# A change to a kernel

A Trainium2 kernel in raw Bass. Each change is traced through the code before it is run; then its result is given, and at the end why.

## The inputs

From the reference program:

~~~python
D_MODEL = 1024
BATCH = 1
SEQ = 256
DEPTH = 1
ATTN_HEADS = 8
ATTN_HD = 64
ATTN_WIDTH = ATTN_HEADS * ATTN_HD
DILATED_PATTERNS = ((128, 1), (512, 4), (2048, 16))
ATTN_BLOCK = 128
DN_HEADS = 4
DN_KD = 128
DN_VD = 128
DN_QK_WIDTH = DN_HEADS * DN_KD
DN_V_WIDTH = DN_HEADS * DN_VD
DN_CONV_DIM = 2 * DN_QK_WIDTH + DN_V_WIDTH
CONV_K = 4
DN_CHUNK = 64
D_MIX = ATTN_WIDTH + DN_V_WIDTH
IN_SPLITS = (ATTN_WIDTH, 2 * ATTN_WIDTH, 3 * ATTN_WIDTH,
             3 * ATTN_WIDTH + DN_CONV_DIM,
             3 * ATTN_WIDTH + DN_CONV_DIM + DN_V_WIDTH,
             3 * ATTN_WIDTH + DN_CONV_DIM + DN_V_WIDTH + DN_HEADS)
IN_COLS = 3 * ATTN_WIDTH + DN_CONV_DIM + DN_V_WIDTH + 2 * DN_HEADS
N_EXPERTS = 32
TOP_K = 4
D_EXPERT = 1024
SWIGLU_LIMIT = 7.0
SWIGLU_ALPHA = 1.702
MOE_BLOCK = 128
NORM_EPS = 1e-6
DEPTH_2 = 2
CHUNK = 64
Q_BLOCK = 128
A_HEADS = 8
A_HEAD_DIM = 64
A_WIDTH = A_HEADS * A_HEAD_DIM
IDX_HEADS = 8
IDX_DIM = 64
TOPK_MAX = 256
B_HEADS = 8
B_V = 64
def setup_inputs(seed=0):
    out = dict(first_inputs(seed))
    for name, value in second_inputs(seed + 1).items():
        if name != "x":
            out[name + "_2"] = value
    return out
def setup_inputs(seed=0):
    import zlib
    import numpy as np
    out = dict(_drawn_inputs(seed))
    spreads = {}
    factors = {'b_router': 3.273,
     'b1': 5.229,
     'b2': 7.308,
     'rel_bias_2': 3.538,
     'a_q_norm_2': 8.0,
     'a_k_norm_2': 8.0,
     'b_cq_norm_2': 8.0,
     'b_ckv_norm_2': 8.0,
     'b_q_norm_2': 8.0,
     'b_k_norm_2': 8.0,
     'b_gate_2': 8.0,
     'conv_b_2': 4.269}
    for name, (base, spread) in spreads.items():
        noise = np.random.default_rng([zlib.crc32(name.encode()), seed]).standard_normal(out[name].shape)
        drawn = base * np.exp(spread * noise) if base else spread * noise
        out[name] = __import__('jax').numpy.asarray(drawn.astype(out[name].dtype))
    for name, factor in factors.items():
        out[name] = (out[name] * factor).astype(out[name].dtype)
    return out
~~~

## The kernel

This version passes the check below. Parts that the changes do not touch are left out, as marked.

~~~python
from contextlib import ExitStack
import numpy as np
import concourse.bass as bass
from concourse import mybir
F32 = mybir.dt.float32
BF16 = mybir.dt.bfloat16
I32 = mybir.dt.int32
ALU = mybir.AluOpType
ACT = mybir.ActivationFunctionType
AX_X = mybir.AxisListType.X
P = 128
T = 256
TT = T // P
D = 1024
KT = D // P
CH = 512
# ... lines 17 to 40 left out
REL = 2 * T
# ... lines 42 to 46 left out
        self.bank, self.nth, self.at, self.used, self.n = [], [], {}, [0] * 8, 0
    def add(self, name, count):
        self.at[name] = len(self.bank)
        for _ in range(count):
            b = self.n % 8
            self.n += 1
            self.bank.append(b)
            self.nth.append(self.used[b])
            self.used[b] += 1
# ... lines 56 to 58 left out
def first_plan():
    p = Plan()
    for name, n in (("hT", 4), ("ag0", 1), ("ad0", 1), ("qk", 4), ("convT", 1), ("rel", 1), ("dq", 6), ("v", 2), ("z", 2), ("ab", 1),
                    ("s0", 2), ("s1", 4), ("ag1", 1), ("ad1", 4), ("t0", 2), ("o0", 1), ("t1", 4), ("o1", 1),
                    ("tm", 6), ("gc", 1), ("row", 2), ("ag2", 1), ("ad2", 4), ("fm", 4), ("kk", 2), ("kq", 2), ("aT", 2),
                    ("p2", 4), ("p4", 2), ("zz", 4), ("xx", 4)):
# ... lines 65 to 70 left out
                    ("ev", 1), ("r3T", 1), ("ovc", 1), ("gT", 1)):
        p.add(name, n)
    return p
def layer_plan():
    p = Plan()
    for name, n in (("hT", 4), ("cv", 1), ("qi", 2), ("m1", 2), ("m2", 2), ("kiT", 1), ("ix0", 2), ("ix1", 4),
# ... lines 77 to 83 stand in the diff
def constants():
    p = np.arange(P)[:, None]
    f = np.arange(P)[None, :]
    s = np.arange(T)[None, :]
    parts = {}
    parts["ident"] = (p == f)
# ... lines 90 to 96 left out
        L = 8 << lv
        parts[f"low{lv}"] = (p // (2 * L) == f // (2 * L)) & ((f // L) % 2 == 1) & ((p // L) % 2 == 0)
    for qt in range(TT):
# ... lines 100 to 105 left out
    half = ROPE // 2
# ... lines 107 to 129 left out
class Banks:
    def __init__(self, plan, banks, full, free, base=None, lap=None):
# ... lines 132 to 139 left out
    def bank(self, name, i=0):
        return self.banks[self.plan(name, i)[0]]
    def room(self, name, i=0):
        b, n = self.count(name, i)
        return self.e[b], n
    def full(self, name, i=0):
        return self.f[self.plan(name, i)[0]]
    def ready(self, name, i=0):
        b, n = self.count(name, i)
        return self.f[b], n + 1
    def free(self, name, i=0):
        return self.e[self.plan(name, i)[0]]
    def taken(self, name, i=0):
        b, n = self.count(name, i)
        return self.e[b], n + 1
# ... lines 155 to 164 left out
def split(ap, n):
    return ap.rearrange("p (a b) -> p a b", a=n)
# ... lines 167 to 195 left out
LFLAGS = [
    "in", "in_ffn",
    "vdone",
    "x_new",
    "ss", "ms", "rs", "h_new",
    "ixa",
    "st_in", "st",
# ... lines 203 to 209 stand in the diff
]
def build_program(nc, A, consts, out):
    table_np, CW = constants()
    NCON = table_np.shape[1]
    J, JL = first_plan(), layer_plan()
    ctx = ExitStack()
    with ctx:
# ... lines 217 to 223 left out
        hbuf = sb("hbuf", TT * D)
# ... lines 225 to 234 left out
        scratch = nc.dram_tensor("bias_rows", (P, 8, REL), F32, kind="Internal").ap()
        S = {n: sem("s_" + n) for n in FLAGS}
        M = {n: sem("moe_" + n) for n in MFLAGS}
        L = {n: sem("layer_" + n) for n in LFLAGS}
        over_in = [sem(f"over_in{s}") for s in range(RING)]
        full = [sem(f"bank_full{b}") for b in range(8)]
        free = [sem(f"bank_free{b}") for b in range(8)]
        slot_in = [sem(f"slot_in{s}") for s in range(RING)]
        B = Banks(J, banks, full, free)
# ... lines 244 to 253 left out
        def area(at, n):
            return arena[:, at:at + n]
# ... lines 256 to 264 left out
        ab = split(tiny(16), TT)
# ... lines 266 to 268 left out
        amax, den = [tiny(8), tiny(8)], [tiny(8), tiny(8)]
# ... lines 270 to 288 left out
        PT = hTbuf[:]
# ... lines 290 to 323 left out
        def modulate(v, then, sh, nw, job, count, deal=whole, held=whole):
# ... lines 325 to 330 left out
                    ins = v.scalar_tensor_tensor(out=hp, in0=xp, scalar=rs[:, tt:tt + 1], in1=sp_, op0=ALU.mult, op1=ALU.mult)
                then(ins)
            for tt in range(TT):
                for hp, sp_ in zip(held(h[:, tt, :]), deal(shift)):
                    ins = v.tensor_tensor(hp, hp, sp_, ALU.add)
# ... lines 336 to 341 stand in the diff
            for i in range(4):
                j = 4 * g + i
                pe.matmul(rows[32 * i:32 * i + 32, :], ident[0:12, j:j + 1].to_broadcast([12, 32]), badr[0:12, :],
                          start=True, stop=False)
            for a in range(4):
# ... lines 347 to 352 left out
            ins.then_inc(B.full(f"ag{g}"), 1)
        def ada_t(pe, g):
            ada_rows_t(pe, g)
            for due in B.all_taken((f"ag{g}", 1), room=(f"ad{g}", 0)):
                pe.wait_ge(*due)
            for i in range(4):
                if i:
                    pe.wait_ge(*B.room(f"ad{g}", i))
                pe.matmul(B.bank(f"ad{g}", i)[:], ident[:, 32 * i:32 * i + 1].to_broadcast([P, P]), ada_rows, start=True,
                          stop=True).then_inc(B.full(f"ad{g}", i), 1)
        def ada_rows_s(act, g):
            act.wait_ge(*B.ready(f"ag{g}"))
            act.activation(ada_rows, B.bank(f"ag{g}")[:], ACT.Copy).then_inc(B.free(f"ag{g}"), 1)
# ... lines 366 to 372 left out
        def soften_v(v, then, B, S, jobs, qt, scale, mask, buf, amax, bias=None):
            nk = P * (qt + 1)
            nh = CH // nk
            p4 = split(buf, 8)
            for j in range(8 // nh):
                v.wait_ge(*B.ready(jobs[0], j))
                hs = slice(j * nh, (j + 1) * nh)
                add = bias[:, hs, :] if bias is not None else mask.unsqueeze(1).to_broadcast([P, nh, nk])
                ins = v.tensor_tensor(p4[:, hs, :], split(B.bank(jobs[0], j)[:], nh), add, ALU.add)
                ins.then_inc(B.free(jobs[0], j), 1)
            for due in B.all_taken((jobs[0], 8 // nh)):
                v.wait_ge(*due)
            if bias is not None:
                then(v.tensor_tensor(p4, p4, mask.unsqueeze(1).to_broadcast([P, 8, nk]), ALU.add))
            then(v.tensor_reduce(amax, p4, AX_X, ALU.max))
            v.tensor_scalar(amax, amax, -scale, None, ALU.mult).then_inc(S["attn_m"], 1)
        def count_v(v, then, S, qt, call, times, buf, den):
            nk = P * (qt + 1)
            p4 = split(buf, 8)
            v.wait_ge(S["attn_e"], call + 1)
            then(v.tensor_tensor(p4, p4, times.unsqueeze(1).to_broadcast([P, 8, nk]), ALU.mult))
            v.tensor_reduce(den, p4, AX_X, ALU.add).then_inc(S["attn_p"], 1)
        def result_v(v, then, B, S, jobs, call, dst, den, flag="attn_e"):
            v.wait_ge(S[flag], call + 1)
            then(v.reciprocal(den, den))
            v.wait_ge(*B.ready(jobs[2]))
            v.tensor_tensor(dst.rearrange("p (a b e) -> p b a e", a=4, b=2),
# ... lines 400 to 405 stand in the diff
            for hd in range(8):
                ins = act.activation(p4[:, hd, :], p4[:, hd, :], ACT.Exp, bias=amax[:, hd:hd + 1], scale=scale,
                                     accum_out=den[:, hd:hd + 1])
            ins.then_inc(S["attn_e"], 1)
        def turned_s(act, B, jobs, qt, PT):
            for j in range(2 * (qt + 1)):
                act.wait_ge(*B.ready(jobs[1], j))
                act.activation(PT[:, j * CH:(j + 1) * CH], B.bank(jobs[1], j)[:], ACT.Copy).then_inc(B.free(jobs[1], j), 1)
        def scores_t(pe, B, jobs, qt, ready, q, k):
            nk = P * (qt + 1)
            nh = CH // nk
            for due in B.all_taken(*ready, room=(jobs[0], 0)):
                pe.wait_ge(*due)
            for j in range(8 // nh):
                if j:
                    pe.wait_ge(*B.room(jobs[0], j))
                for i in range(nh):
                    hd = head(j * nh + i)
# ... lines 424 to 429 stand in the diff
                pe.wait_ge(*B.room(jobs[1], j))
                for i in range(4):
                    blk = 4 * j + i
# ... lines 433 to 447 stand in the diff
            ins.then_inc(S["ss"], 1)
        def out_of_psum(act, name, n, dst):
            for j in range(n):
                act.wait_ge(*B.ready(name, j))
                act.activation(dst(j), B.bank(name, j)[:], ACT.Copy).then_inc(B.free(name, j), 1)
        def to_features(pe, B, name, src, kts=KT):
            for j in range((kts + 1) // 2):
                pe.wait_ge(*B.room(name, j))
                for k in range(2 * j, min(2 * j + 2, kts)):
                    for tt in range(TT):
                        at = (k - 2 * j) * T + tt * P
                        ins = pe.transpose(B.bank(name, j)[:, at:at + P], src(k, tt), ident)
                ins.then_inc(B.full(name, j), 1)
# ... lines 461 to 464 left out
        def feature_major(pe, B, name, j, w, first, turned=None):
            pe.wait_ge(*B.room(name, j))
            for i in range(2):
                for k in range(KT):
                    if turned and i == 0 and k % 2 == 0:
                        pe.wait_ge(*B.taken(turned, k // 2))
                    ins = pe.matmul(B.bank(name, j)[:, i * T:(i + 1) * T], w[:, k, (first + i) * P:(first + i + 1) * P],
                                    hT[:, k, :], start=(k == 0), stop=(k == KT - 1))
            ins.then_inc(B.full(name, j), 1)
        def token_major(pe, B, name, j, xs, ws, kts, width=CH, turned=None):
            pe.wait_ge(*B.room(name, j))
            for k in range(kts):
                if turned and k % 2 == 0:
                    pe.wait_ge(*B.taken(turned, k // 2))
                ins = pe.matmul(B.bank(name, j)[:, 0:width], xs(k), ws(k), start=(k == 0), stop=(k == kts - 1))
            ins.then_inc(B.full(name, j), 1)
# ... lines 481 to 502 left out
        XJOBS = (0, 2, 1, 3)
# ... lines 504 to 511 left out
        def delta_v(v, then):
            v.wait_ge(*B.taken("ab"))
# ... lines 514 to 521 left out
            v.reciprocal(beta, sp_b).then_inc(S["gb"], 1)
# ... lines 523 to 531 left out
            v.tensor_tensor(Kt, Kt, qk_r[:, 8:16].unsqueeze(2).to_broadcast([P, 8, P]), ALU.mult).then_inc(S["kqn"], 1)
# ... lines 533 to 607 left out
        def delta_s(act):
            act.wait_ge(*B.taken("ab"))
# ... lines 610 to 615 left out
            for j in range(6):
                act.wait_ge(*B.ready("tm", j))
                act.activation(tile4((Qt, Kt, Vt)[j // 2], j % 2), b4("tm", j), ACT.Copy).then_inc(B.free("tm", j), 1)
# ... lines 619 to 625 left out
            for j in range(4):
                act.wait_ge(*B.ready("fm", j))
                act.activation(tile4((QTn, KTn)[j // 2], j % 2), b4("fm", j), ACT.Copy).then_inc(B.free("fm", j), 1)
            for nm, dst in (("aT", (AT,)), ("p2", (P2, P2T)), ("p4", (P4,))):
                for j in range(2 * len(dst)):
                    act.wait_ge(*B.ready(nm, j))
                    act.activation(tile4(dst[j // 2], j % 2), b4(nm, j), ACT.Copy).then_inc(B.free(nm, j), 1)
            for lv in range(4):
                for j in range(2):
                    act.wait_ge(*B.ready(f"bx{lv}", j))
                    act.activation(tile4(T1, j), b4(f"bx{lv}", j), ACT.Copy).then_inc(B.free(f"bx{lv}", j), 1)
            for nm, dst in (("u0", tile4(Vnew, 0)), ("u1", tile4(Vnew, 1)), ("wT", WT), ("st", St)):
                act.wait_ge(*B.ready(nm))
                act.activation(dst, b4(nm), ACT.Copy).then_inc(B.free(nm), 1)
        def delta_t(pe):
            def four(name, i, one, tt):
                pe.wait_ge(*B.room(name, i))
                for hd in range(4):
                    ins = one(b4(name, i)[:, hd, :], 4 * tt + hd)
                ins.then_inc(B.full(name, i), 1)
# ... lines 646 to 654 left out
            pe.wait_ge(*B.room("gc"))
# ... lines 656 to 658 left out
            pe.matmul(gb[:, 8:12], c("ones"), gdec[:, 0, :], start=True, stop=True).then_inc(B.full("gc"), 1)
# ... lines 660 to 682 left out
            def updates(name, jobs, rhs, before):
                for n, j in enumerate(jobs):
                    if (name, n) == ("xx", 0):
                        for i in range(2):
                            pe.wait_ge(*B.taken("p4", i))
# ... lines 688 to 693 left out
            for lv in range(4):
# ... lines 695 to 700 left out
                jobs = XJOBS if lv < 3 else XJOBS[1::2]
# ... lines 702 to 806 left out
            v.tensor_scalar(hot, c("blk", NB3), posc, flagc, ALU.is_equal, ALU.mult).then_inc(S["ov_hot"], 1)
# ... lines 808 to 970 left out
        def moe_t(pe):
# ... lines 972 to 988 left out
            pe.matmul(bk[:, NE:2 * NE], c("ones"), sel[:, 0, :], start=False, stop=True).then_inc(B.full("rk"), 1)
            pe.wait_ge(*B.room("cnt"))
            for tt in range(TT):
                ins = pe.matmul(B.bank("cnt")[0:NB3, 0:1], sel3[:, tt, :], c("ones")[:, 0:1], start=(tt == 0), stop=(tt == 1))
            ins.then_inc(B.full("cnt"), 1)
            pe.wait_ge(*B.taken("cnt"))
            pe.wait_ge(*B.room("pos"))
            pe.matmul(B.bank("pos")[0:NB3, 0:1], c("before", NB3)[:, 0:NB3], flagc, start=True, stop=True)\
              .then_inc(B.full("pos"), 1)
            pe.wait_ge(S["ov_hot"], 1)
            pe.wait_ge(*B.room("ev"))
            pe.matmul(B.bank("ev")[0:1, 0:16], c("ev", NB3), hot, start=True, stop=True)
            pe.matmul(B.bank("ev")[0:1, 32:33], flagc, c("ones", NB3)[:, 0:1], start=True, stop=True)\
              .then_inc(B.full("ev"), 1)
            pe.wait_ge(*B.room("r3T"))
# ... lines 1004 to 1006 left out
            ins.then_inc(B.full("r3T"), 1)
            pe.wait_ge(*B.taken("r3T"))
            pe.wait_ge(*B.room("ovc"))
            for i in range(4):
                pe.matmul(B.bank("ovc")[:, 16 * i:16 * i + 16], r3T[0:NB3, i, :], hot, start=True, stop=True)
            pe.matmul(B.bank("ovc")[0:2 * NE, 64:80], c("rep", NB3), hot, start=True, stop=True).then_inc(B.full("ovc"), 1)
            pe.wait_ge(S["gates"], 1)
            pe.wait_ge(*B.room("gT"))
            for tt in range(TT):
                ins = pe.transpose(B.bank("gT")[0:NE, tt * P:(tt + 1) * P], gatet[:, tt, 0:NE], ident)
            ins.then_inc(B.full("gT"), 1)
# ... lines 1018 to 1020 left out
            def weights(i, ch):
                if isinstance(i, int) and i == 0 and ch < 4:
                    s = (N1 + ch) % RING
                    return view(s, ch), (slot_in[s], 16 * (per_slot[s] + 1))
                if ch < 4:
                    s = (N1 + 4 + ch) % RING
                    return view(s, ch), (slot_in[s], 16 * (per_slot[s] + (1 if ch < 2 else 2)) + 16 * (i - 1))
                if isinstance(i, int) and i == NE:
                    s = (N1 + ch) % RING
                    return view(s, ch), (slot_in[s], 16 * (per_slot[s] + NE + 1))
                s = (N1 + 4 + ch) % RING
                return view(s, ch), (slot_in[s], 16 * (per_slot[s] + 2) + 16 * i)
# ... lines 1033 to 1085 left out
            def down(F, n, i, wts):
                pe.wait_ge(F["aT"], n + 1)
                for a, flag in enumerate(("y_h", "y_f")):
# ... lines 1089 to 1092 left out
                    ins.then_inc(F[flag], 1)
# ... lines 1094 to 1158 left out
        def later_sync(sp):
# ... lines 1160 to 1165 left out
            for qt in range(TT):
                nk = P * (qt + 1)
                for odd in range(2):
                    at = qt * 8 * P + odd * 4 * nk
                    src = bass.AP(scratch.tensor, odd * REL + T - 1 - P * qt, [[8 * REL - 1, P], [2 * REL, 4], [1, nk]])
                    sp.dma_start(split(biasbuf[:, at:at + 4 * nk], 4), src).then_inc(S["rel_in"], 16)
# ... lines 1172 to 1202 left out
            with sp.Fori(0, (NOV - 1) // GROUP) as g:
                with sp.If(g * GROUP + 1 < nov):
                    with sp.Fori(0, GROUP) as k:
                        j = g * GROUP + 1 + k
                        e = sp.value_load(ovi[0:1, bass.ds(j, 1)], min_val=0, max_val=NE - 1)
                        for ch in range(RING):
                            flag, last = before[ch]
                            sp.wait_ge(M[flag], last)
# ... lines 1211 to 1238 left out
        bst_ss, bst_r = param(32), param(32)
        cqT, ckvT = split(area(7 * D, 3 * T), 3), split(area(11776, 2 * T), 2)
        E0 = RING2 * SLOT
        def extra(at, n):
            return ring[:, E0 + at:E0 + at + n]
# ... lines 1244 to 1250 stand in the diff
        mtmp = [area(7 * D + CH * i, CH) for i in range(2)]
        mT = split(extra(0, 2 * D), KT)
        actT = split(extra(0, FT * T), FT)
        yval, ygat, fe = ([area(CH * (3 * i + k), CH) for i in range(2)] for k in range(3))
        bias_t = [split(biasbuf[:, 0:8 * P], 8), split(biasbuf[:, 8 * P:8 * P + 8 * T], 8)]
# ... lines 1256 to 1298 left out
        jobs2 = {nm: [(f"{nm}s{qt}", f"{nm}t{qt}", f"{nm}o{qt}") for qt in range(TT)] for nm in "ab"}
        NPAR = 12
        def layer_params(sp, l):
            cr = A["conv_w_2"][l].rearrange("j (a n) -> (j a) n", n=P)
            for dst, src in ((normw[1][:], A["norm_mix_2"][l].partition_broadcast(P)),
# ... lines 1304 to 1314 left out
                sp.dma_start(dst, src).then_inc(L["in"], 16)
        def layers_sync(sp):
            sp.wait_ge(S["acc_f"], 1)
            for l in range(LAYERS):
                BL = layer_banks(l)
                for n, (kts, width, srcs, reader) in enumerate(loads2):
# ... lines 1321 to 1328 left out
                    else:
                        bank = JL(name, i)[0]
                        sp.wait_ge(full[bank], BL.value(bank, 0))
# ... lines 1332 to 1393 left out
        def layers_v(v):
            for l in range(LAYERS):
                BL = layer_banks(l)
                done = [0]
                def then(ins):
                    done[0] += 1
                    ins.then_inc(L["vdone"], 1)
                    v.wait_ge(L["vdone"], V_LINKS * l + done[0])
# ... lines 1402 to 1404 left out
                for qt in range(TT):
                    nk = P * (qt + 1)
                    nh = CH // nk
                    for j in range(8 // nh):
                        v.wait_ge(*BL.taken(f"ix{qt}", j))
                        for i in range(nh):
                            place = j * nh + i
# ... lines 1412 to 1442 left out
                for r in range(SELK // 8):
                    src = score if r == 0 else swork
# ... lines 1445 to 1456 left out
                for at, m, w in ((0, q16, w_aq), (16, k16, w_ak)):
                    then(v.tensor_tensor(m, m, st_r[:, at:at + 16].unsqueeze(2).to_broadcast([P, 16, 64]), ALU.mult))
                    v.tensor_tensor(m, m, w.unsqueeze(1).to_broadcast([P, 16, 64]), ALU.mult).then_inc(L["an_q"], 1)
# ... lines 1460 to 1493 left out
                for at, m, w in ((0, q16, w_bq), (16, k16, w_bk)):
                    v.wait_ge(L["bst"], 2 * l + at // 16 + 1)
                    then(v.tensor_tensor(m, m, bst_r[:, at:at + 16].unsqueeze(2).to_broadcast([P, 16, BQK]), ALU.mult))
                    v.tensor_tensor(m, m, w.unsqueeze(1).to_broadcast([P, 16, BQK]), ALU.mult).then_inc(L["bn"], 1)
                def gates_v(i):
# ... lines 1499 to 1502 left out
                    v.reciprocal(gs, gs).then_inc(L["gsig"], 1)
                def soften(nm, qt, n):
                    if nm == "a":
                        soften_v(v, then, BL, L, jobs2[nm][qt], qt, AHD ** -0.5, selm[qt], expo2[qt], amax[qt],
                                 bias=bias_t[qt])
# ... lines 1508 to 1531 stand in the diff
                    v.tensor_tensor(mtmp[j % 2], BL.bank("pb", j)[:], gate_s[:, tt, D + half * CH:D + (half + 1) * CH], ALU.mult)\
                     .then_inc(BL.free("pb", j), 1)
                    v.wait_ge(*BL.taken("pb", j))
                    v.wait_ge(*BL.taken("pa", j))
                    v.tensor_tensor(h[:, tt, half * CH:(half + 1) * CH], gate_s[:, tt, half * CH:(half + 1) * CH],
                                    mtmp[j % 2], ALU.add).then_inc(L["mg"], 1)
                norm_v(v, BL, "wo", 2 * l + 1, normw[0])
                for i in range(UPC):
                    for part, y in enumerate((yval[i % 2], ygat[i % 2])):
                        v.wait_ge(L["yconv"], 2 * UPC * l + 2 * i + part + 1)
                        pb = split(BL.bank("up", 2 * i + part)[:], 2)
                        y2 = split(y, 2)
                        for back in (1, 2):
                            for k in range(2):
                                m = part * FT + 2 * i + k
                                ins = v.scalar_tensor_tensor(out=y2[:, k, back:], in0=pb[:, k, 0:T - back],
# ... lines 1548 to 1562 left out
        def layers_s(act):
            for l in range(LAYERS):
# ... lines 1565 to 1573 left out
                def copy(name, n, dst, width=CH, f=ACT.Copy, scale=1.0):
                    for j in range(n):
                        act.wait_ge(*BL.ready(name, j))
                        act.activation(dst(j), BL.bank(name, j)[:, 0:width], f, scale=scale).then_inc(BL.free(name, j), 1)
                def pair(dst):
                    return lambda j: dst[:, 2 * j:2 * j + 2, :].rearrange("p a b -> p (a b)")
# ... lines 1580 to 1582 left out
                for j in range(2):
                    act.wait_ge(*BL.ready("m1", j))
                    pb = BL.bank("m1", j)
                    act.activation(kidup[:, j, 0:64], pb[:, 0:64], ACT.Copy)
                    act.activation(kidup[:, j, 64:128], pb[:, 0:64], ACT.Copy)
                    act.activation(m1[:, j, :], pb[:, 0:M1], ACT.Copy).then_inc(BL.free("m1", j), 1)
# ... lines 1589 to 1600 left out
                def turned(name, dst, kts):
                    for j in range((kts + 1) // 2):
                        k = min(2, kts - 2 * j)
                        act.wait_ge(*BL.ready(name, j))
                        act.activation(dst[:, 2 * j:2 * j + k, :].rearrange("p a b -> p (a b)"), BL.bank(name, j)[:, 0:k * T],
                                       ACT.Copy).then_inc(BL.free(name, j), 1)
# ... lines 1607 to 1617 left out
                for j in range(4):
                    w = CH if j % 2 == 0 else 256
                    act.wait_ge(*BL.ready("uq", j))
                    act.activation(qb[:, j // 2, (j % 2) * CH:(j % 2) * CH + w], BL.bank("uq", j)[:, 0:w], ACT.Copy)\
                       .then_inc(BL.free("uq", j), 1)
                turned("qaT", qaT, 4)
                turned("kaT", kaT, 4)
                for j in range(4):
                    tt, half = j // 2, j % 2
                    act.wait_ge(*BL.ready("ukv", j))
                    pb = split(BL.bank("ukv", j)[:], 4)
                    act.activation(vb[:, tt, half * 256:(half + 1) * 256].rearrange("p (h e) -> p h e", h=4), pb[:, :, 64:128],
                                   ACT.Copy)
                    act.activation(kb[:, tt, half * 384:(half + 1) * 384].rearrange("p (h e) -> p h e", h=4)[:, :, 0:64],
                                   pb[:, :, 0:64], ACT.Copy).then_inc(BL.free("ukv", j), 1)
                gates_s(0)
                for name, dst in (("qbT", qbT), ("kbT", kbT)):
                    for j in range(4):
                        act.wait_ge(*BL.ready(name, j))
                        act.activation(dst[0:BQK, 2 * j:2 * j + 2, :].rearrange("p a b -> p (a b)"),
                                       BL.bank(name, j)[0:BQK, :], ACT.Copy).then_inc(BL.free(name, j), 1)
                exps(0)
# ... lines 1640 to 1654 stand in the diff
                for i in range(UPC):
                    for part, y in enumerate((yval[i % 2], ygat[i % 2])):
                        act.wait_ge(*BL.ready("up", 2 * i + part))
                        if i >= 2:
                            act.wait_ge(L["act"], UPC * l + i - 1)
                        pb = split(BL.bank("up", 2 * i + part)[:], 2)
                        for k in range(2):
                            m = part * FT + 2 * i + k
                            ins = act.activation(split(y, 2)[:, k, :], pb[:, k, :], ACT.Identity,
# ... lines 1664 to 1669 left out
        def layers_t(pe):
            for l in range(LAYERS):
                BL = layer_banks(l)
                nth = [0]
                def weights():
                    view, landed, value = w2_slot(nth[0], l)
                    nth[0] += 1
                    pe.wait_ge(landed, value)
                    return view
                def tokens(name, w, kts, src=hT, widths=(CH,), turned=None):
                    for tt in range(TT):
                        c0 = 0
                        for i, width in enumerate(widths):
                            token_major(pe, BL, name, tt * len(widths) + i, lambda k: src[:, k, tt * P:(tt + 1) * P],
                                        lambda k: w[:, k, c0:c0 + width], kts, width, None if tt or i else turned)
                            c0 += width
                def features_by_tile(name, src, ready):
                    for tt in range(TT):
                        for j in range(4):
                            if tt == 0:
                                pe.wait_ge(*BL.room(name, j))
                            if j % 2 == 0:
                                flag, count = ready(tt, j // 2)
                                pe.wait_ge(flag, count)
# ... lines 1694 to 1696 left out
                            if tt == TT - 1:
                                ins.then_inc(BL.full(name, j), 1)
                def features(name, src, kts=KT):
                    to_features(pe, BL, name, lambda k, tt: src[:, tt, k * P:(k + 1) * P], kts)
                def wait_taken(name, n):
                    for due in BL.all_taken((name, n)):
                        pe.wait_ge(*due)
                if l:
                    pe.wait_ge(*BL.room("hT", 0))
# ... lines 1706 to 1709 left out
                pe.wait_ge(*BL.room("cv"))
                for i in range(2):
                    ins = pe.transpose(BL.bank("cv")[:, 88 * i:88 * i + 88], conv_rows[i][0:88, :], ident[0:88, 0:88])
                ins.then_inc(BL.full("cv"), 1)
# ... lines 1714 to 1719 left out
                pe.wait_ge(*BL.room("kiT"))
                for tt in range(TT):
                    ins = pe.transpose(BL.bank("kiT")[:, tt * P:(tt + 1) * P], kidup[:, tt, :], ident)
                ins.then_inc(BL.full("kiT"), 1)
                wait_taken("kiT", 1)
                wait_taken("qi", 2)
                for qt in range(TT):
                    nk = P * (qt + 1)
                    nh = CH // nk
                    for j in range(8 // nh):
                        pe.wait_ge(*BL.room(f"ix{qt}", j))
                        for i in range(nh):
                            hd = head(j * nh + i)
# ... lines 1733 to 1736 left out
                        ins.then_inc(BL.full(f"ix{qt}", j), 1)
                def gates_t(i):
                    for tt in range(TT):
                        pe.wait_ge(*BL.room(f"g{i}", tt))
                    for tt in range(TT):
                        r = 32 * tt
                        pe.matmul(BL.bank(f"g{i}", tt)[:], ident[r:r + 4, r + i:r + i + 1].to_broadcast([4, P]),
                                  gate_rows[r:r + 4, :], start=True, stop=False)
                    w = weights()
                    for tt in range(TT):
# ... lines 1747 to 1749 left out
                        ins.then_inc(BL.full(f"g{i}", tt), 1)
                def scores(n):
                    qt, nk = n % 2, P * (n % 2 + 1)
                    if n < 2:
                        scores_t(pe, BL, jobs2["a"][qt], qt, [("qaT", 2), ("kaT", 2), ("av", 2)],
                                 lambda hd: qaT[64 * (hd % 2):64 * (hd % 2) + 64, hd // 2, qt * P:(qt + 1) * P],
                                 lambda hd: kaT[64 * (hd % 2):64 * (hd % 2) + 64, hd // 2, 0:nk])
                    else:
                        scores_t(pe, BL, jobs2["b"][qt], qt, [("qbT", 4), ("kbT", 4), ("ukv", 4)],
# ... lines 1759 to 1766 stand in the diff
                to_features(pe, BL, "cqT", lambda k, tt: m1[:, tt, 72 + k * P:72 + (k + 1) * P], 3)
                to_features(pe, BL, "ckvT", lambda k, tt: m2[:, tt, k * P:(k + 1) * P], 2)
                tokens("av", weights(), KT)
                wait_taken("cqT", 2)
                tokens("uq", weights(), 3, src=cqT, widths=(CH, 256))
                pe.wait_ge(L["an_q"], 2 * l + 2)
                features("qaT", qa, 4)
                features("kaT", ka, 4)
                wait_taken("ckvT", 1)
                tokens("ukv", weights(), 2, src=ckvT, widths=(CH, CH))
                gates_t(0)
                for name, src in (("qbT", qb), ("kbT", kb)):
                    pe.wait_ge(L["bn"], 2 * l + (1 if name == "qbT" else 2))
                    for j in range(4):
                        pe.wait_ge(*BL.room(name, j))
                        for i in range(4):
                            hd, tt = 2 * j + i // 2, i % 2
                            ins = pe.transpose(BL.bank(name, j)[0:BQK, i * P:(i + 1) * P], src[:, tt, hd * BQK:(hd + 1) * BQK],
                                               ident)
                        ins.then_inc(BL.full(name, j), 1)
                scores(0)
                gates_t(1)
                scores(1)
                gates_t(2)
                values(0)
                scores(2)
                gates_t(3)
# ... lines 1794 to 1806 stand in the diff
                    for half in range(2):
                        token_major(pe, BL, "wo", 2 * tt + half, lambda k: mT[:, k, tt * P:(tt + 1) * P],
                                    lambda k: ws[half][:, k, :], KT, turned=None if tt or half else "mT")
                pe.wait_ge(*BL.room("fT", 0))
                keep_running(pe, BL.bank("fT", 0), 12)
                features_by_tile("fT", h, lambda tt, half: (L["h_new"], normed(2 * l + 1, tt + 1)))
                for i in range(UPC):
                    w = weights()
                    for part in range(2):
                        feature_major(pe, BL, "up", 2 * i + part, w, 2 * part, None if i or part else "fT")
                for j in range(4):
                    pe.wait_ge(*BL.room("dn", j))
                def down_t(tt, ks, first, last):
                    for k in ks:
                        pe.wait_ge(L["act"], UPC * l + k // 2 + 1)
                        for half in range(2):
                            ins = pe.matmul(BL.bank("dn", 2 * tt + half)[:], actT[:, k, tt * P:(tt + 1) * P],
                                            w_of[k][:, k % 4, half * CH:(half + 1) * CH], start=(k == first), stop=(k == last))
                            if k == last:
                                ins.then_inc(BL.full("dn", 2 * tt + half), 1)
# ... lines 1827 to 1846 left out
        def _(sp):
# ... lines 1848 to 1853 left out
            for n, (dst, src, _) in enumerate(loads1):
# ... lines 1855 to 1872 left out
                sp.dma_start(dst, src).then_inc(slot_in[n % RING], 16)
# ... lines 1874 to 1900 left out
        def _(v):
            done = [0]
            def then(ins):
                done[0] += 1
                ins.then_inc(chain_v, 1)
                v.wait_ge(chain_v, done[0])
# ... lines 1907 to 1910 left out
            v.tensor_copy(silu_c, cs_d.unsqueeze(2).to_broadcast([P, KT, 32])).then_inc(S["cs"], 1)
# ... lines 1912 to 1918 left out
            turned = B.bank("ad0")[:].rearrange("p (b i r) -> p i b r", b=4, i=4)[:, :, :, 0]
            v.tensor_copy(shift_c, turned[:, 0:2, :])
            v.tensor_scalar(scale_c, turned[:, 2:4, :], 1.0, None, ALU.add).then_inc(B.free("ad0"), 1)
# ... lines 1922 to 1935 left out
            for j in range(6):
                v.wait_ge(S["conv_y"], j + 1)
                pb = bview(B.bank("dq", j), 2)
# ... lines 1939 to 1966 left out
        def _(act):
# ... lines 1968 to 1982 left out
            act.activation(conv_c, B.bank("convT")[:, 0:48], ACT.Copy).then_inc(B.free("convT"), 1)
            act.wait_ge(*B.taken("convT"))
            act.wait_ge(*B.ready("rel"))
            act.activation(relrow, B.bank("rel")[0:8, :], ACT.Copy, scale=float(AHD ** 0.5)).then_inc(B.free("rel"), 1)
# ... lines 1987 to 2003 left out
            act.wait_ge(*B.ready("ab"))
            act.activation(ab, split(B.bank("ab")[:, 0:16], 2), ACT.Copy).then_inc(B.free("ab"), 1)
# ... lines 2006 to 2019 left out
        def _(pe):
# ... lines 2021 to 2027 left out
            pe.wait_ge(*B.room("ad0"))
            for b in range(4):
                ins = pe.transpose(B.bank("ad0")[:, b * P:(b + 1) * P], ada_rows[:, b * P:(b + 1) * P], ident)
            ins.then_inc(B.full("ad0"), 1)
# ... lines 2032 to 2034 left out
            for nm, per in (("qk", 2), ("qk", 2), ("dq", 2), ("dq", 2), ("dq", 2)):
                if n == in_at + 2:
                    pe.wait_ge(S["con_in"], 16)
                    pe.wait_ge(S["small_in"], 8 * 16)
                    pe.wait_ge(*B.room("convT"))
                    pe.transpose(B.bank("convT")[:, 0:48], convrow[0:48, :], ident[0:48, 0:48]).then_inc(B.full("convT"), 1)
                    pe.wait_ge(*B.room("rel"))
                    pe.matmul(B.bank("rel")[0:8, :], thin[0:32, 0:8], c("bucket", 32), start=True, stop=True)\
                      .then_inc(B.full("rel"), 1)
# ... lines 2044 to 2058 left out
            pe.wait_ge(*B.room("ab"))
# ... lines 2060 to 2070 left out
            for qt in range(TT):
                values_t(pe, B, S, jobs1[qt], qt, qt, lambda hd, kt: av[:, kt, hd * 64:(hd + 1) * 64], expo[qt], PT,
                         flag="attn_p")
# ... lines 2074 to 2155 left out
~~~

## The check

Each version is built for the chip and then run in the instruction-level simulator with its race detector on. The run must end, and the outputs must be finite and agree with the reference within bounds. A version can fail by a data race, a semaphore race, a deadlock, NaN or inf, wrong values, a read of memory that it has not written, or a refusal by the build. The simulator fills memory that was never written with NaN and refuses most reads of bytes that still belong to an earlier tile.

## Change 1, to the kernel above

~~~diff
--- before.py
+++ after.py
@@ -77,7 +77,7 @@
                     ("aq", 2), ("ak", 2), ("cqT", 2), ("ckvT", 1), ("av", 2), ("uq", 4), ("qaT", 2), ("kaT", 2),
                     ("ukv", 4), ("g0", 2), ("qbT", 4), ("kbT", 4), ("as0", 2), ("g1", 2), ("as1", 4), ("g2", 2),
                     ("at0", 2), ("ao0", 1), ("bs0", 2), ("g3", 2), ("at1", 4), ("ao1", 1), ("bs1", 4), ("bt0", 2),
-                    ("bo0", 1), ("yaT", 2), ("pa", 4), ("bt1", 4), ("bo1", 1), ("ybT", 2), ("pb", 4), ("mT", 4),
+                    ("bo0", 1), ("pa", 4), ("pb", 4), ("bt1", 4), ("bo1", 1), ("mT", 4),
                     ("wo", 4), ("fT", 4), ("up", 2 * UPC), ("dn", 4)):
         p.add(name, n)
     return p
@@ -203,7 +203,7 @@
     "an_c", "an_q",
     "gsig",
     "b_in", "bst", "bn",
-    "attn_m", "attn_e",
+    "attn_m", "attn_e", "attn_p",
     "mg",
     "yconv", "fexp", "act",
     "out",
@@ -336,6 +336,8 @@
                 ins.then_inc(S["h_new"], 1)
         def head(place):
             return 2 * (place % 4) + place // 4
+        def place_of(hd):
+            return hd // 2 + 4 * (hd % 2)
         def ada_rows_t(pe, g):
             pe.wait_ge(*B.room(f"ag{g}"))
             rows = B.bank(f"ag{g}")
@@ -400,6 +402,12 @@
                             B.bank(jobs[2])[:].rearrange("p (b a e) -> p b a e", a=4, b=2),
                             den.rearrange("p (b a) -> p b a", b=2).unsqueeze(3).to_broadcast([P, 2, 4, 64]), ALU.mult)\
              .then_inc(B.free(jobs[2]), 1)
+        def shares_v(v, then, S, qt, call, buf, den):
+            p4 = split(buf, 8)
+            v.wait_ge(S["attn_e"], call + 1)
+            then(v.reciprocal(den, den))
+            v.tensor_tensor(p4, p4, den.unsqueeze(2).to_broadcast([P, 8, P * (qt + 1)]), ALU.mult).then_inc(S["attn_p"], 1)
+            v.wait_ge(S["attn_p"], call + 1)
         def exps_s(act, S, qt, call, scale, buf, amax, den):
             p4 = split(buf, 8)
             act.wait_ge(S["attn_m"], call + 1)
@@ -424,6 +432,17 @@
                     ins = pe.matmul(B.bank(jobs[0], j)[:, i * nk:(i + 1) * nk], q(hd), k(hd), start=True, stop=True)
                 ins.then_inc(B.full(jobs[0], j), 1)
         def values_t(pe, B, S, jobs, qt, call, val, buf, PT, flag="attn_e"):
+            turn_t(pe, B, S, jobs, qt, call, buf, flag)
+            pe.wait_ge(*B.room(jobs[2]))
+            for place in range(8):
+                for kt in range(qt + 1):
+                    blk = place * (qt + 1) + kt
+                    if blk % 4 == 0:
+                        pe.wait_ge(*B.taken(jobs[1], blk // 4))
+                    ins = pe.matmul(B.bank(jobs[2])[:, place * 64:(place + 1) * 64], PT[:, blk * P:(blk + 1) * P],
+                                    val(head(place), kt), start=(kt == 0), stop=(kt == qt))
+            ins.then_inc(B.full(jobs[2]), 1)
+        def turn_t(pe, B, S, jobs, qt, call, buf, flag):
             p4 = split(buf, 8)
             pe.wait_ge(S[flag], call + 1)
             for j in range(2 * (qt + 1)):
@@ -433,15 +452,6 @@
                     hd, kt = blk // (qt + 1), blk % (qt + 1)
                     ins = pe.transpose(B.bank(jobs[1], j)[:, i * P:(i + 1) * P], p4[:, hd, kt * P:(kt + 1) * P], ident)
                 ins.then_inc(B.full(jobs[1], j), 1)
-            pe.wait_ge(*B.room(jobs[2]))
-            for place in range(8):
-                for kt in range(qt + 1):
-                    blk = place * (qt + 1) + kt
-                    if blk % 4 == 0:
-                        pe.wait_ge(*B.taken(jobs[1], blk // 4))
-                    ins = pe.matmul(B.bank(jobs[2])[:, place * 64:(place + 1) * 64], PT[:, blk * P:(blk + 1) * P],
-                                    val(head(place), kt), start=(kt == 0), stop=(kt == qt))
-            ins.then_inc(B.full(jobs[2]), 1)
         def mean_squares(act, count):
             for tt in range(TT):
                 ins = act.activation(h[:, tt, :], x[:, tt, :], ACT.Square, accum_out=ss[:, tt:tt + 1])
@@ -1244,7 +1254,6 @@
         qbT, kbT = split(extra(0, 2 * D), 8), split(extra(2 * D, 2 * D), 8)
         qb, kb = split(extra(4 * D, 1536), TT), split(extra(4 * D + 1536, 1536), TT)
         vb = split(extra(4 * D + 3072, D), TT)
-        ya, yb = split(area(4 * D, D), TT), split(area(5 * D, D), TT)
         yaT, ybT = split(area(9728, D), 4), split(area(10752, D), 4)
         expo2 = [area(8 * D, 8 * P), hbuf[:, 0:8 * T]]
         PT2 = extra(4 * D, 8 * T)
@@ -1508,24 +1517,28 @@
                     else:
                         soften_v(v, then, BL, L, jobs2[nm][qt], qt, BQK ** -0.5, c(f"blkneg{qt}"), expo2[qt], amax[qt])
                 v.wait_ge(S["rel_in"], 16 * 2 * TT)
+                def shares(n):
+                    shares_v(v, then, L, n % 2, 4 * l + n, expo2[n % 2], den[n % 2])
                 soften("a", 0, 0)
                 gates_v(0)
+                shares(0)
                 soften("a", 1, 1)
                 gates_v(1)
-                result_v(v, then, BL, L, jobs2["a"][0], 4 * l, ya[:, 0, :], den[0])
+                shares(1)
+                v.wait_ge(*BL.ready("ao0"))
                 soften("b", 0, 2)
                 gates_v(2)
-                result_v(v, then, BL, L, jobs2["a"][1], 4 * l + 1, ya[:, 1, :], den[1])
+                shares(2)
+                v.wait_ge(*BL.ready("ao1"))
                 soften("b", 1, 3)
-                result_v(v, then, BL, L, jobs2["b"][0], 4 * l + 2, yb[:, 0, :], den[0])
                 gates_v(3)
+                shares(3)
                 v.wait_ge(L["gsig"], 4 * l + 4)
                 for j in range(4):
                     tt, half = j // 2, j % 2
                     g = gate_s[:, tt, half * CH:(half + 1) * CH]
                     v.wait_ge(*BL.ready("pa", j))
                     v.tensor_tensor(g, BL.bank("pa", j)[:], g, ALU.mult).then_inc(BL.free("pa", j), 1)
-                result_v(v, then, BL, L, jobs2["b"][1], 4 * l + 3, yb[:, 1, :], den[1])
                 for j in range(4):
                     tt, half = j // 2, j % 2
                     v.wait_ge(*BL.ready("pb", j))
@@ -1640,15 +1653,21 @@
                 gates_s(1)
                 exps(1)
                 gates_s(2)
+                def heads_s(name, dst, qt):
+                    act.wait_ge(*BL.ready(name))
+                    act.activation(dst[:, :, qt * P:(qt + 1) * P], split(BL.bank(name)[:], 4), ACT.Copy)\
+                       .then_inc(BL.free(name), 1)
                 turned_s(act, BL, jobs2["a"][0], 0, PT2)
+                heads_s("ao0", yaT, 0)
                 exps(2)
                 gates_s(3)
                 turned_s(act, BL, jobs2["a"][1], 1, PT2)
+                heads_s("ao1", yaT, 1)
                 turned_s(act, BL, jobs2["b"][0], 0, PT2)
-                copy("yaT", 2, pair(yaT))
+                heads_s("bo0", ybT, 0)
                 exps(3)
                 turned_s(act, BL, jobs2["b"][1], 1, PT2)
-                copy("ybT", 2, pair(ybT))
+                heads_s("bo1", ybT, 1)
                 copy("mT", 4, pair(mT))
                 squares("wo")
                 copy("fT", 4, pair(hT))
@@ -1759,8 +1778,22 @@
                                  lambda hd: qbT[0:BQK, hd, qt * P:(qt + 1) * P], lambda hd: kbT[0:BQK, hd, 0:nk])
                 def values(n):
                     val = va if n < 2 else vb
-                    values_t(pe, BL, L, jobs2["ab"[n // 2]][n % 2], n % 2, 4 * l + n,
-                             lambda hd, kt: val[:, kt, hd * 64:(hd + 1) * 64], expo2[n % 2], PT2)
+                    qt, jobs = n % 2, jobs2["ab"[n // 2]][n % 2]
+                    turn_t(pe, BL, L, jobs, qt, 4 * l + n, expo2[qt], "attn_p")
+                    pe.wait_ge(*BL.room(jobs[2]))
+                    seen = set()
+                    for two in range(4):
+                        for kt in range(qt + 1):
+                            for g in range(2):
+                                blk = place_of(2 * two + g) * (qt + 1) + kt
+                                if blk // 4 not in seen:
+                                    seen.add(blk // 4)
+                                    pe.wait_ge(*BL.taken(jobs[1], blk // 4))
+                                hd = 2 * two + g
+                                ins = pe.matmul(BL.bank(jobs[2])[64 * g:64 * g + 64, two * P:(two + 1) * P],
+                                                val[:, kt, hd * 64:(hd + 1) * 64], PT2[:, blk * P:(blk + 1) * P],
+                                                start=(kt == 0), stop=(kt == qt))
+                    ins.then_inc(BL.full(jobs[2]), 1)
                 tokens("aq", weights(), KT)
                 tokens("ak", weights(), KT)
                 pe.wait_ge(L["an_c"], l + 1)
@@ -1794,13 +1827,17 @@
                 values(1)
                 scores(3)
                 values(2)
-                wait_taken("ao1", 1)
-                features("yaT", ya, 4)
-                tokens("pa", weights(), 4, src=yaT, widths=(CH, CH), turned="yaT")
+                def project_t(name, w, src, heads, tiles):
+                    for tt in tiles:
+                        pe.wait_ge(*BL.taken(f"{heads}{tt}"))
+                        for half in range(2):
+                            token_major(pe, BL, name, 2 * tt + half, lambda k: src[:, k, tt * P:(tt + 1) * P],
+                                        lambda k: w[:, k, half * CH:(half + 1) * CH], 4)
+                project_t("pa", weights(), yaT, "ao", (0, 1))
+                wpb = weights()
+                project_t("pb", wpb, ybT, "bo", (0,))
                 values(3)
-                wait_taken("bo1", 1)
-                features("ybT", yb, 4)
-                tokens("pb", weights(), 4, src=ybT, widths=(CH, CH), turned="ybT")
+                project_t("pb", wpb, ybT, "bo", (1,))
                 features_by_tile("mT", h, lambda tt, half: (L["mg"], 4 * l + 2 * tt + half + 1))
                 ws = [weights(), weights()]
                 for tt in range(TT):
~~~

### Trace

1. The hunks in order.
 - Layer plan: `yaT` 2 and `ybT` 2 go, and `pb` 4 moves in front of `bt1` and `bo1`.
 - `LFLAGS`: adds `attn_p`.
 - `place_of(hd)`: new inverse of `head`.
 - `shares_v`: scales the exponentials in SBUF by 1/den and increments `attn_p`.
 - `values_t` is split; `turn_t` keeps the transposes.
 - Views `ya`, `yb` go.
 - `layers_v`: four `result_v` calls go; `shares(0..3)` and waits on `ready("ao0")` and `ready("ao1")` come.
 - `layers_s`: `heads_s` copies `ao*`/`bo*` to `yaT`/`ybT`; the two `copy` calls go.
 - `layers_t` `values`: writes transposed outputs, [64, 128] at partitions `64 * g`.
 - `layers_t` tail: `project_t` replaces the `features` and `tokens` calls, with `pb` tile 0 before `values(3)`.

2. Head mapping. `head(place) = 2*(place%4) + place//4`; `place_of(0)`=0, `place_of(1)`=4, `place_of(5)`=6, `place_of(7)`=7, and `head` returns 0, 1, 5, 7. The bank `ao0` gets head 2·two+g at partitions 64g to 64g+63, columns two·128. `split(bank, 4)` into `yaT[:, :, qt*P:(qt+1)*P]` makes row 64g+d of slice `two` feature 128·two+64g+d, which equals hd·64+d. The projection contracts the expected order.

3. New matmuls. Stationary `val[:, kt, 64 columns]` is [128, 64] and moving PT2 block is [128, 128], so the output is [64, 128] at start partition 0 or 64: legal column starts. For qt=1 the g=0 and g=1 groups interleave in one bank. Does one `start=True` clear the other's bits? The Trainium skill's PSUM page gives the zero region as the bank times the quadrants written: g=0 takes quadrants 0 and 1, g=1 takes 2 and 3. The next `two` starts after both groups of the last have ended, and clearing bits leaves data. Arithmetic is sound.

4. PT2 waits. For qt=1, two=0: blk 0, 8, 1, 9 wait for tags 0 and 2; two=2 gives blk 4, 12 and tags 1 and 3. Every tag is waited before its first block. Overwriting PT2 by the next `turned_s` needs the next `ready(jobs[1])`, whose transposes follow the previous value matmuls on the PE, which complete in program order.

5. `shares_v`. It waits `attn_e >= call+1`, then reciprocal through `then`, then the multiply increments `attn_p`. Does the link count `V_LINKS` change? Each removed `result_v` had one `then`, each `shares_v` has one, four against four. PE waits `attn_p` 4l+n+1, met by `shares(n)`. Counts agree.

6. Bank order. Take pa0 as bank r. Eight entries earlier is `ao1`, so pa0 follows ao1, pa1..pa3 follow bs1_0..2, pb0 follows bs1_3, pb1 and pb2 follow bt0_0 and bt0_1, pb3 follows bo0. Then bt1_0..3 follow pa0..pa3, bo1 follows pb0, mT0..2 follow pb1..pb3, mT3 follows bt1_0. PE issues pb2 and pb3 after bt1 and bo1, though the plan lists them before; they share no bank with either, so bank use stays in plan order.

7. Deadlock? `values(3)` waits `attn_p` 4l+4 (from `shares(3)`), then room for bt1_0, that is pa0 taken. V reads the pa banks after `shares(3)` and `gsig >= 4l+4`; they were issued before `values(3)`. bo1 needs pb0 taken; V's pb loop at j=0 needs only `ready("pb", 0)`, issued before `values(3)`. V's pb loop at j=2 needs pb2, after bo1 and `heads_s("bo1")`; ACT gets there through `exps(3)` and `turned_s`. The earlier waits, `ready("ao0")` and `ready("ao1")`, depend on `shares(0)` and `shares(1)`, which precede them. No cycle on the printed lines.

8. Reuse of `expo2[0]`. `soften("b", 0, 2)` writes it after `v.wait_ge(*BL.ready("ao0"))`, whose increment is behind the transposes of `values(0)`. `expo2[1]` is likewise rewritten by `soften("b", 1, 3)` after `ready("ao1")`. Both are ordered.

9. Last use of `expo2[1]`. It is `hbuf[:, 0:8 * T]`, columns 0 to 2047, all of `sb("hbuf", TT * D)`. The PE reads it in `turn_t` of `values(3)`: 16 transposes over bt1_0..3. Who writes hbuf next? V's merge: `v.tensor_tensor(h[:, tt, half * CH:(half + 1) * CH], ..., mtmp[j % 2], ALU.add)`. The definition of `h` is left out; its [P, TT, D] use and the `hbuf` name and size indicate it is that buffer. At j=0 the write covers columns 0 to 511.

10. What orders this write after the transposes? Removed: `result_v(... jobs2["b"][1], 4 * l + 3, yb[:, 1, :], den[1])`, which waited `ready("bo1")` before the pb loop. Then too, all of pb followed `values(3)`. Now V at j=0 waits only `ready("pb", 0)`, `taken("pb", 0)` and `taken("pa", 0)`. The first is signalled by `project_t("pb", wpb, ybT, "bo", (0,))`, issued ahead of `values(3)`; the other two are V's own releases. None implies a bt1 transpose has run.

11. Run by hand: V completes `shares(3)`, so `attn_p` is 4l+4, then releases pa0..pa3. PE may start bt1_0 when pa0 is released and bt1_3 when pa3 is. Immediately after pa3, V reads pb0 and writes columns 0 to 511. bt1_0 reads hd 0 and 1, columns 0 to 511. Could the release of pa0 earlier serve as an order? It lets the PE begin; V never waits for its end. At j=1 the same holds for columns 512 to 1023 and bt1_1. At j=2, `ready("pb", 2)` follows `values(3)` on the PE and closes tile 1. Tile 0 remains open.

12. Remaining places. `mtmp` lies at 7168 to 8191, below `expo2[0]` at 8192. `yaT` (9728 to 10751) is now written after ao0 instead of ao1; neighbours in those columns are left out. `ybT` tile 1 is written in other columns than the PE reads for tile 0. The slot release behind `reader` in `loads2` is not printed. One more semaphore is added; the total is not printed.

13. Weighing: mapping, accumulation, bank order and link counts hold. The unordered pair is V's merge write to `h` tile 0 against PE's transposes of `expo2[1]` for b tile 1. It exists on every schedule as a missing edge, and the race detector should report it before any value comparison. It rests on `h` being a view of `hbuf`. The forecast is a data race.

Verdict before the run: it fails with a data race (chance of passing: 6 in 100).

### Result

The version failed with a data race.

~~~text
RaceCondition: Single-core race (core 0)
WRITE(hbuf) without proper synchronization with prior op READ(hbuf) which is PE instruction #3587, but this WRITE is only synchronized with PE instructions through #3582.
Prior Instruction I-5751 :  PE Matmult wait:S[bank_free6]>=26 out=[dt.float32@bank6_set:[[512, 128], [1, 128]]] in=[dt.float32@con_set:[[3346, 128], [1, 128]], dt.float32@hbuf_set:[[2048, 128], [1, 128]]] start_tensor_calc=True stop_tensor_calc=True is_transpose=True tile_size=(128, 128) tile_position=(0, 0) 
Current Instruction I-1630 : DVE TensorTensor wait:S[bank_free6]>=26 out=[dt.float32@hbuf_set:[[2048, 128], [1, 512]]] in=[dt.float32@arena_set:[[16800, 128], [1, 512]], dt.float32@arena_set+7168:[[16800, 128], [1, 512]]] op=AluOpType.add  update:S[layer_mg]++1
~~~

## Trying a fix

Steps 9 to 11 found this. PE #3587 is the first bt1_0 transpose, reading `hbuf` columns 0 to 127; DVE I-1630 is the j=0 merge, synchronized only through #3582. A repair must make V wait for bt1_3 before the `pb` loop, after every `pa` release.

~~~diff
--- before.py
+++ after.py
@@ -1540,4 +1540,5 @@
                     v.wait_ge(*BL.ready("pa", j))
                     v.tensor_tensor(g, BL.bank("pa", j)[:], g, ALU.mult).then_inc(BL.free("pa", j), 1)
+                v.wait_ge(*BL.ready("bt1", 3))
                 for j in range(4):
                     tt, half = j // 2, j % 2
~~~

The last transpose of bt1_3 signals its bank, and PE completes in order, so all 16 reads of `expo2[1]` precede the merge. bt1_0 to bt1_3 need pa0 to pa3 released, which V has done before the new wait; PE needs nothing from the `pb` loop until bo1, so no cycle forms. No count changes. The main risk is a second fault in left-out lines, such as the slot release through `reader` or neighbours of `yaT`. Chance of passing: 86 in 100.

The patched version passed the check.

The pass confirms the forecast for the simulator; the patched version was not run on a chip. It cures the fault, with slightly more order than needed. "must make V wait for bt1_3 before the `pb` loop" is too strong: bt1_1 covers tile 0, and the wait may stand just before the merge write. The patch gives up overlap of the first `pb` multiply and pb0's release with the transposes.

## Why change 1 failed

The deciding rule, from the message, is that a write needs synchronization with the prior read. The Trainium skill's architecture page calls unsynced concurrent access to the same memory a real hazard. Before the change, `result_v` waited for `ready("bo1")` ahead of the merge. Afterwards V's merge and PE's first transpose both hang on the release of `pa0`, and one event that lets both go orders neither. A chip could transpose merged values instead of shares (not run).

The trace in hindsight. The forecast of a data race was right, and steps 9 to 11 decided it. Step 9 inferred that `h` is `hbuf`, since the lines that define it are left out; the message's WRITE(hbuf) settles it. The pass of the patched version settles for the simulator the doubts left in step 12: the `yaT` neighbours, the `reader` slot release and the number of semaphores. It also agrees with steps 3, 5 and 7 on accumulation, link counts and deadlock.

To carry over. When a wait on the result of a block that reads a shared buffer is removed or moved, check that each later write to the buffer is still ordered after those reads, by a wait on a signal raised by the last of them or by work that completes after them. A bank release that lets the reader start does not show that it finished.
